# A change to a kernel

A Trainium2 kernel in raw Bass. Each change is traced through the code before it is run; then its result is given, and at the end why.

## The inputs

From the reference program:

~~~python
D_MODEL = 1024
BATCH = 1
SEQ = 256
DEPTH = 1
DEC_BATCH = 8
DEC_SEQ = 8
PAST_LEN = 2048
PAGE_SIZE = 128
W_LRU = D_MODEL
N_LRU_BLOCKS = 8
LRU_BLOCK = W_LRU // N_LRU_BLOCKS
CONV_WIDTH = 4
LRU_C = 8.0
RWKV_HEAD = 64
N_RWKV_HEADS = D_MODEL // RWKV_HEAD
W_RWKV = N_RWKV_HEADS * RWKV_HEAD
LORA_W = 64
LORA_A = 64
LORA_G = 160
RWKV_COLS = 3 * W_RWKV + LORA_W + LORA_A + LORA_G
GN_EPS = 64e-5
IN_COLS = 2 * W_LRU + RWKV_COLS + 2 * D_MODEL
N_GROUPS = 4
EXPERTS_PER_GROUP = 8
N_EXPERTS = N_GROUPS * EXPERTS_PER_GROUP
D_EXPERT = 256
TOP_K_INNER = 2
NORM_EPS = 1e-6
kernel_name = 'hawk_rwkv7_hier_moe_step'
~~~

The reference program's inputs, by name, type and shape:

~~~text
x_prompt: float32 [1, 256, 1024]
x_sample: float32 [8, 8, 1024]
state_conv: float32 [1, 8, 3, 1024]
state_lru: float32 [1, 8, 1024]
state_shift: float32 [1, 8, 3360]
state_wkv: float32 [1, 8, 16, 64, 64]
norm1: float32 [1, 1024]
w_in: float32 [1, 1024, 7456]
conv_w: float32 [1, 4, 1024]
conv_b: float32 [1, 1024]
lru_wx: float32 [1, 8, 128, 128]
lru_bx: float32 [1, 1024]
lru_wa: float32 [1, 8, 128, 128]
lru_ba: float32 [1, 1024]
lru_a_param: float32 [1, 1024]
rwkv_mu: float32 [1, 3360]
rwkv_w0: float32 [1, 1024]
rwkv_w2: float32 [1, 64, 1024]
rwkv_a0: float32 [1, 1024]
rwkv_a2: float32 [1, 64, 1024]
rwkv_g2: float32 [1, 160, 1024]
rwkv_k_k: float32 [1, 1024]
rwkv_k_a: float32 [1, 1024]
rwkv_r_k: float32 [1, 16, 64]
rwkv_ln_w: float32 [1, 1024]
rwkv_ln_b: float32 [1, 1024]
w_out: float32 [1, 1024, 1024]
norm2: float32 [1, 1024]
router_group: float32 [1, 1024, 4]
router_group_b: float32 [1, 4]
router_expert: float32 [1, 1024, 32]
router_expert_b: float32 [1, 32]
exp_gate: float32 [1, 32, 1024, 256]
exp_up: float32 [1, 32, 1024, 256]
exp_down: float32 [1, 32, 256, 1024]
final_norm: float32 [1024]
~~~

## The kernel

This version passes the check below. Parts that the changes do not touch are left out, as marked.

~~~python
from contextlib import ExitStack
import concourse.bass as bass
from concourse import mybir
F32 = mybir.dt.float32
I32 = mybir.dt.int32
U32 = mybir.dt.uint32
ALU = mybir.AluOpType
ACT = mybir.ActivationFunctionType
AX = mybir.AxisListType
P = 128
D = 1024
KC = D // P
# ... lines 13 to 15 left out
N = NPROMPT + NSAMPLE
# ... lines 17 to 22 left out
RWKV = 3 * D + 64 + 64 + 160
# ... lines 24 to 27 left out
NG, NE_G, NE, DE = 4, 8, 32, 256
CAP = 64
NOV = (2 * N) // (CAP + 1)
QROWS = 512
RING = 6
EMPTY = 4096
COL = {"lx": 0, "ly": D, "r": 2 * D, "k": 3 * D, "v": 4 * D, "gl": 2 * D + RWKV, "gr": 3 * D + RWKV}
# ... lines 35 to 40 left out
        self.order, self.before = order, [x[1] for x in before]
# ... lines 42 to 52 left out
LAST = Products(OWN[:2] + [(f"rows{g}", "a") for g in range(6)] + OWN[2:3] + [("rows6", "a"), ("rows7", "a")] + OWN[3:], AHEAD.order)
# ... lines 54 to 60 left out
for _n, _w in (("ident", 128), ("misc", 4), ("blk", 128), ("blkmean", 128), ("maskp", 128), ("masks", 128), ("lev", 6 * 64),
               ("m0", N), ("m1", N), ("tri", 128), ("ones", 128), ("bm", 8), ("i64", 64), ("e64", 32), ("g4", 4), ("g8", 8),
               ("j9", NOV), ("j64", CAP), ("k64", NE + NOV + 1), ("half01", 1)):
# ... lines 64 to 67 left out
def make_consts():
# ... lines 69 to 74 left out
    put("ident", (r == q) * 1.0)
# ... lines 76 to 96 left out
    put("e64", np.tile(np.arange(NE) * CAP + 1, (P, 1)))
    put("g4", np.tile(NG - np.arange(NG), (P, 1)))
    put("g8", np.tile(NE_G - np.arange(NE_G), (P, 1)))
    put("j9", np.tile(np.arange(NOV), (P, 1)))
    put("misc", np.tile([[-0.5 * E_M05, GN_EPS, EPS, 1.0]], (P, 1)))
    put("j64", np.tile(np.arange(CAP) + 1, (P, 1)))
    put("k64", np.tile(np.arange(NE + NOV + 1) * CAP + 0.5, (P, 1)))
    put("half01", (r >= CAP) * 1.0)
    tok = np.arange(P)[:, None] + P * np.arange(3)[None]
    ids = (np.concatenate([tok, tok + QROWS], 1) - EMPTY).astype(np.float32)
    return c, ids
class Chain:
    def __init__(self, eng, sem, i=0, per=0, before=0):
        self.eng, self.sem, self.base, self.n = eng, sem, (i * per + before if per else 0), 0
    def go(self, ins):
        ins.then_inc(self.sem, 1)
        self.n += 1
    def wait(self):
        self.eng.wait_ge(self.sem, self.base + self.n)
    def step(self, ins):
        self.go(ins)
        self.wait()
# ... lines 119 to 121 left out
def hawk_rwkv7_moe(nc, a, o):
    ctx = ExitStack()
    with ctx:
        def sb(name, shape, dt=F32):
            return ctx.enter_context(nc.sbuf_tensor(name, shape, dt))
        sems = {}
        def S(name):
            if name not in sems:
                sems[name] = ctx.enter_context(nc.semaphore("s_" + name))
            return sems[name]
        bank = [ctx.enter_context(nc.psum_tensor(f"bank{j}", [P, 512], F32)) for j in range(8)]
# ... lines 133 to 135 left out
        ident, blk = C("ident"), C("blk")
# ... lines 137 to 142 left out
        n2 = sb("n2", [P, KC])
# ... lines 144 to 160 left out
        scratch2 = sb("scratch2", [P, 3 * D])
        xt = scratch2[:, :].rearrange("p (t d) -> p t d", t=3)
        scratch = sb("scratch", [P, 4096])
        xn = scratch[:, 0:3 * D].rearrange("p (t d) -> p t d", t=3)
        strows = scratch[0:32, 3 * D:4 * D]
# ... lines 166 to 216 left out
        def stacked(n, rows=slice(0, P), swap=0):
            c = bk_at + P * n + CH * swap
            return vecs[rows, c:c + P]
# ... lines 220 to 255 left out
        mflat = merged[:].rearrange("p k n -> p (k n)")
        wo = [wall[:, j * D:j * D + D] for j in range(7)] + [vecs[:, 8192:8192 + D]]
        x1 = wkv[:, 0:3 * D].rearrange("p (t d) -> p t d", t=3)
        xn2 = wkv[:, 3 * D:6 * D].rearrange("p (t d) -> p t d", t=3)
        x1h, xn2h = x1[:, 2, 0:512], xn2[:, 2, 0:512]
        ONE_HOT, ON_CHIP = 2, 2
        disp = wkv[:, 2560:2560 + 3 * ONE_HOT * CAP].rearrange("p (t e s) -> p t e s", t=3, e=ONE_HOT)
        fnh = scratch3[:, D:D + 512]
# ... lines 264 to 266 left out
        wdn = [scratch2[:, 0:2048], wall[:, 4096:6144], wkv[:, 3 * D:3 * D + 2048], xflat[:, 0:2048], None]
        dn_parts = {4: [wkv[:, 5 * D:6 * D], mflat[:, 2048:2560], xflat[:, 2048:2560]],
                    5: [wall[:, 6144:7168], wkv[:, 2560:3072], wkv[:, 6144:6656]]}
        def down(b, j, d):
            if b == RING:
                return once_dn[2 * j + d]
            if b < 4:
                return wdn[b][:, D * j + 512 * d:D * j + 512 * d + 512]
# ... lines 275 to 278 left out
            if b == RING:
                return once_gu[:, :, k, :] if k < KC - 1 else once_k7
            return shared[k // 4][:, 0:2048].rearrange("p (g k f) -> p g k f", g=2, k=4)[:, :, k % 4, :]
        once = sb("once", [P, 2 * (KC - 1) * DE])
        once_gu = once[:].rearrange("p (g k f) -> p g k f", g=2, k=KC - 1)
        spent = consts[:, CONST["blk"][0]:CONST["m1"][1]]
        once_k7 = spent[:, 0:512].rearrange("p (g f) -> p g f", g=2)
        once_dn = [spent[:, 512:1024], spent[:, 1024:1536], rtb[:], lasts[:, 0:512]]
        def buf(e):
            return e if e <= RING else (e - RING - 1) % RING
        def use(e):
            return 1 if e <= RING else (e - RING - 1) // RING + 2
        def held_by(e):
            return e - RING if use(e) > 2 else e - RING - 1
# ... lines 293 to 299 stand in the diff
        th, hh, hT = (vecs[:, 9216 + 128 * j:9344 + 128 * j] for j in range(3))
        ya = [wall[:, 0:3 * D].rearrange("p (t d) -> p t d", t=3), scratch[:, 0:3 * D].rearrange("p (t d) -> p t d", t=3)]
        late = consts[:, CONST["blk"][0]:CONST["m1"][1]]
        slotT = [late[:, 256 * t:256 * t + 256].rearrange("p (e c) -> p e c", e=ON_CHIP) for t in range(2)]
        slotT.append(late[:, 512:640].rearrange("p (e c) -> p e c", e=ON_CHIP))
        dup = late[:, 640:1408].rearrange("p (t e c) -> p t e c", t=3, e=ON_CHIP)
        fnb = consts[:, CONST["blk"][0] + 640:CONST["blk"][0] + 640 + D]
        gate2 = [vrows, vT]
        fb = [bank[j] for j in (0, 1, 2, 5, 4)]
        sl2, ge, ge2 = (sb(n, [P, 3 * ON_CHIP]).rearrange("p (t e) -> p t e", t=3) for n in ("sl2", "ge", "ge2"))
        rw = sb("rw", [P, KC, NG + NE])
        rb = sb("rb", [P, NG + NE])
        lg = sb("lg", [P, 3, NG + NE])
        r1 = sb("r1", [P, 3, 24])
        dg, cg, ohg = sb("dg", [P, 3, NG]), sb("cg", [P, 3, NG]), sb("ohg", [P, 3, NG])
        le, leg, cand = sb("le", [P, 3, NE_G, NG]), sb("leg", [P, 3, NE_G]), sb("cand", [P, 3, NE_G])
        oh = [sb("oh1", [P, 3, NE_G]), sb("oh2", [P, 3, NE_G])]
        OH = [wkv[:, 6656 + 96 * q:6752 + 96 * q].rearrange("p (t g e) -> p t g e", t=3, g=NG) for q in range(2)]
        Mk, slot = sb("Mk", [P, 3, NE]), sb("slot", [P, 3, NE])
        cnt, xe, incl, exb = (sb(n, [P, NE]) for n in ("cnt", "xe", "incl", "exb"))
        le9 = vecs[0:1, 8192:8192 + NOV * NE].rearrange("p (j e) -> p j e", j=NOV)
        ovf = sb("ovf", [1, 16])
        ovi = sb("ovi", [1, 16], I32)
        ids = sb("ids_sb", [P, 6])
        sl6, dv6 = sb("sl6", [P, 6]), sb("dv6", [P, 6])
# ... lines 325 to 332 stand in the diff
        yhalf = ybuf.rearrange("r (h f) -> (r h) f", h=2)
        assert at[0] <= 6848 and taken_to[0] <= 2080 and taken_to[1] <= 2144, (at, taken_to)
        block = ctx.enter_context(nc.Block())
        def vcol(name, i, j=0):
            return vT[:, bass.ds(i + (VEC[name] + j), 1)]
        def tpbank(L, name):
            return bank[L.bank(name)][:, 0:N]
        def tp_ready(eng, L, i, name):
            eng.wait_ge(S("tp"), L.made(i, name))
        def taken(eng, L, i, name):
            e, n = L.taken(i, L.names.index(name))
            eng.wait_ge(S("taken_" + e), n)
        def seq(ap, at, pad, a0, a1):
            return ap[:, at:at + NB * (pad + TB)].rearrange("p (b t) -> p b t", b=NB)[:, :, a0:a1]
# ... lines 347 to 359 left out
        def _(sp):
# ... lines 361 to 363 left out
            sp.dma_start(wbuf["lx"][:], w_in[:, :, 5 * D:5 * D + 128]).then_inc(S("w_lx"), 16)
            sp.dma_start(wbuf["ly"][:], w_in[:, :, 5 * D + 128:5 * D + 256]).then_inc(S("w_ly"), 16)
# ... lines 366 to 368 left out
            sp.dma_start(wbuf["gl"][:, :, 0:32], w_in[:, :, 5 * D + 256:5 * D + 288]).then_inc(S("w_gl"), 16)
# ... lines 370 to 373 left out
            def next_loads(i, p):
                if i is not None:
                    free(i, "za")
                for dst, src in small:
                    sp.dma_start(dst, src[:, bass.ds(p * P, P)]).then_inc(S("w2a2_in"), 16)
                if i is not None:
                    free(i, "lx")
                for n in ("r", "k", "v", "lx"):
                    src = w_in[:, :, bass.ds(p * P + COL[n], P)]
                    if i is None and n == "lx":
# ... lines 384 to 390 left out
            def own_loads(i, first):
                for n in ["ly", "gl", "gr"]:
                    src = w_in[:, :, bass.ds(i * P + COL[n], P)]
# ... lines 394 to 396 left out
                    if n == "ly":
                        if not first:
                            sp.wait_ge(S("s0t"), i)
                        for h in range(2):
                            for x in range(2):
                                src = heads[h, x, :, :, bass.ds(i, 1), :].rearrange("v b q k -> v b (q k)")
                                sp.dma_start(s0raw[at64(x), :, HEAD * h:HEAD * h + HEAD], src).then_inc(S("s0_in"), 16)
                for j, name in enumerate(("lru_wx", "lru_wa")):
                    src = a[name][0].rearrange("n d e -> d n e")[:, bass.ds(i, 1), :].rearrange("d n e -> d (n e)")
                    sp.dma_start(wxa[:, j, :], src).then_inc(S("wxa_in"), 16)
                for dst, src in lora:
                    src = src[:, bass.ds(i * P, P)]
# ... lines 409 to 417 left out
            def gu_src(name, e):
                return a[name][0].rearrange("e (p k) f -> p e (k f)", k=KC)[:, bass.ds(e, 1), :].rearrange("p e x -> p (e x)")
            def dn_src(e):
                return a["exp_down"][0].rearrange("e (j p) d -> p e j d", p=P)[:, bass.ds(e, 1)].rearrange("p e j d -> p (e j) d")
            def load_gu(b, e):
                for g, name in enumerate(("exp_gate", "exp_up")):
                    if b < 5:
                        sp.dma_start(wgu[b][:, g].rearrange("p k f -> p (k f)"), gu_src(name, e)).then_inc(S(f"ewg{b}"), 16)
                    else:
                        for x in range(2):
                            sp.dma_start(shared[x][:, D * g:D * g + D], gu_src(name, e)[:, D * x:D * x + D]).then_inc(S("ewg5"), 16)
# ... lines 429 to 445 left out
            def load_dn(b, e, parts=(0, 1, 2)):
                if b < 4:
                    sp.dma_start(wdn[b].rearrange("p (j d) -> p j d", j=2), dn_src(e)).then_inc(S(f"ewd{b}"), 16)
                else:
                    for x in parts:
                        t, (j, c0, c1) = dn_parts[b][x], ((0, 0, D), (1, 0, 512), (1, 512, D))[x]
# ... lines 452 to 471 left out
            sp.wait_ge(S("xn2d"), 64)
# ... lines 473 to 479 left out
            def next_gu(e):
                sp.wait_ge(S("gu"), held_by(e) + 1)
                load_gu(buf(e), e)
            def next_dn(e):
                sp.wait_ge(S("dn"), held_by(e) + 1)
                load_dn(buf(e), e)
# ... lines 486 to 495 left out
            n_ov = sp.value_load(ovi[0:1, NOV:NOV + 1], min_val=0, max_val=NOV)
            with sp.If(n_ov > 0):
                with sp.Fori(0, NOV) as j:
                    e = sp.value_load(ovi[0:1, bass.ds(j, 1)], min_val=0, max_val=NE - 1)
# ... lines 500 to 502 left out
                sp.wait_ge(S("y_out0"), 8 * (NE - ON_CHIP) + 16 * NOV)
            sp.wait_ge(S("gu"), max(LAST_OF[2], LAST_OF[4]) + 1)
            for j in range(2):
                sp.wait_ge(S(f"y_out{j}"), 8 * (NE - ON_CHIP))
            for q in range(2):
                for t in range(2):
                    sp.dma_start(ya[q][:, t, :], ybuf[QROWS * q + t * P:QROWS * q + t * P + P, :]).then_inc(S(f"ya{q}{t}"), 16)
                for h in range(2):
                    src = ybuf[QROWS * q + NPROMPT:QROWS * q + N, 512 * h:512 * h + 512]
# ... lines 512 to 520 left out
        def _(pool):
            for name, key in VECTORS[7:]:
                pool.dma_start(vec_rows(name), vec_src(name, key)).then_inc(S("pool_dma"), 16)
            pool.dma_start(ids[:], a["ids"]).then_inc(S("rt_in"), 16)
            pool.dma_start(rw[:, :, 0:NG], a["router_group"][0].rearrange("(k p) g -> p k g", p=P)).then_inc(S("rt_in"), 16)
            pool.dma_start(rw[:, :, NG:], a["router_expert"][0].rearrange("(k p) g -> p k g", p=P)).then_inc(S("rt_in"), 16)
            pool.dma_start(n2[:], a["norm2"].rearrange("o (p k) -> p (o k)", k=KC)).then_inc(S("rt_in"), 16)
            pool.dma_start(rb[:, 0:NG], a["router_group_b"].broadcast_to([P, NG])).then_inc(S("rt_in"), 16)
            pool.dma_start(rb[:, NG:], a["router_expert_b"].broadcast_to([P, NE])).then_inc(S("rt_in"), 16)
            pool.wait_ge(S("first_in"), 16)
            pool.wait_ge(S("merged"), 1)
            for q in range(2):
                for j in range(N // 64):
                    pool.dma_start(ybuf[QROWS * q + 64 * j:QROWS * q + 64 * j + 64, :].rearrange("r (n c) -> r n c", c=64),
                                   ident[0:64, None, 64:128].broadcast_to([64, D // 64, 64])).then_inc(S("pool_dma"), 16)
# ... lines 536 to 557 stand in the diff
            def carry(cell):
                nc.gpsimd.tensor_tensor(ovf[0:1, cell:cell + 1], misc[0:1, 0:1], misc[0:1, 0:1], ALU.add).then_inc(S("o_idx"), 1)
            n_ov = pool.value_load(ovi[0:1, NOV:NOV + 1], min_val=0, max_val=NOV)
            with pool.If(n_ov > 0):
                with pool.Fori(0, NOV) as j:
# ... lines 563 to 573 stand in the diff
                pool.wait_ge(S("y_out0"), 8 * (NE - ON_CHIP) + 16 * NOV)
        @block.tensor
        def _(pe):
            mm, tr = nc.tensor.matmul, nc.tensor.transpose
            pe.wait_ge(S("first_in"), 16)
            pe.wait_ge(S("vec_in"), 16 * 7)
            pe.wait_ge(S("pool_dma"), 16 * 6)
            tr(bank[0][:, 0:128], vrows[:], ident).then_inc(S("vecT"), 1)
            for j in range(6):
                t, (_, n) = j // 2, TILES[j // 2]
                b = bank[3 + j % 4]
                pe.wait_ge(S("xn"), t + 1)
                if j >= 4:
                    pe.wait_ge(S("xnT"), j - 3)
# ... lines 588 to 591 left out
            def states():
                pe.wait_ge(S("st_in"), 16 * 7)
                for c in range(KC):
                    tr(bank[2][:, 32 * c:32 * c + 32], strows[:, c * P:c * P + P], ident[0:32, 0:32])
                for c in range(NMU):
                    w = min(P, RWKV - c * P)
                    tr(bank[1][0:w, 8 * c:8 * c + 8], shrows[:, c * P:c * P + w], ident[0:8, 0:8])
                tr(bank[2][:, 256:256 + NMU + KC], murows[0:NMU + KC, :], ident[0:NMU + KC, 0:NMU + KC]).then_inc(S("vecT"), 1)
# ... lines 600 to 608 left out
            def unread(b, n):
                for _ in range(n):
                    mm(b, ident, ident[:, None, :].broadcast_to([P, b.shape[1] // P, P]), start=True, stop=True)
            def room(L, i, name):
                j = L.names.index(name) - 2
                if j < 0 and L is not AHEAD:
# ... lines 615 to 641 left out
            def turn(i, first, last):
# ... lines 643 to 647 left out
                def own(u, e):
                    b = bank[2 + u % 2] if u < 4 else bank[7 if e else 4]
                    rows, cols = place(u, e)
                    c, n = 256 * (u // 2) + 128 * e if u < 4 else 0, cols.start // CH
                    return mm(b[:, c:c + 128], stacked(n, rows, e if u == 4 else 0), ar[rows, 0:2, cols], start=True, stop=True)
# ... lines 653 to 660 left out
                for j in range(2):
# ... lines 662 to 665 left out
                    for e in range(2):
                        tr(b[:, 128 * e:128 * e + 128], stacked(2 * j + e), ident)
                    tr(b[:, 384:512], vm[:, 128 - c0:256 - c0], ident)
                    tr(b[:, 256:384], ar[:, 0, c0:c0 + 128], ident).then_inc(S("tm_ps"), 1)
                def samples():
                    pe.wait_ge(S("am"), i * 3 + 3)
                    for h in range(2):
                        unit = ident[:, at64(h)]
# ... lines 674 to 679 left out
                    for b in range(4):
                        q = tr(bank[4][:, 128 * b:128 * b + 128], s0raw[:, b, :], ident)
                    q.then_inc(S("s0t"), 1)
                def ahead(n, half, needs):
# ... lines 684 to 687 left out
                    else:
                        rows(2 * "rkv".index(n) + half)
# ... lines 690 to 692 left out
                def rows(g):
                    room(L, i, f"rows{g}")
                    for c in range(*ROWS[g]):
                        w, at = min(P, RWKV - c * P), P * (c - ROWS[g][0])
                        q = tr(bank[L.bank(f"rows{g}")][0:9, at:at + w], lastP[0:w, c, :], ident[0:w, 0:w])
# ... lines 698 to 740 left out
                if last:
                    rows(6)
                    rows(7)
# ... lines 744 to 790 left out
                def from_state(c):
# ... lines 792 to 797 left out
                    mm(bank[5][:, 128 * c:128 * c + 128], ident, St, start=True, stop=False, skip_group_check=True)
# ... lines 799 to 816 left out
                for c in range(1, NCH):
# ... lines 818 to 821 left out
                    if c == 1:
# ... lines 823 to 825 left out
                        for h in range(2):
                            q = mm(bank[7][at64(h), 256:N], ysm[:, 1].rearrange("p b t -> p (b t)"), ident[:, at64(h)],
# ... lines 828 to 852 left out
                tr(bank[4][:, 0:128], Sst[:, NCH - 1, :], ident)
                pe.wait_ge(S("supd"), i + 1)
                for b in range(4):
                    q = tr(bank[7][:, 128 * b:128 * b + 128], s1T[:, 2 * b:2 * b + 2, :].rearrange("p b v -> p (b v)"), ident)
# ... lines 857 to 892 left out
            def x2(t):
                n = TILES[t][1]
                pe.wait_ge(S("x1r"), t + 1)
                if t == 2:
                    pe.wait_ge(S("xn2T"), 3)
                    for c in range(4):
                        q = tr(bank[7][:, c * P:c * P + P], x1h[:, c * P:c * P + P], ident)
                    q.then_inc(S("x2T_ps"), 1)
                    return
                for j in range(2):
                    if t:
                        pe.wait_ge(S("xn2T"), 2 * t + j - 1)
                    for c in range(4):
                        d = (4 * j + c) * P
                        q = tr(bank[0 if j else 7][:, c * P:c * P + n], x1[0:n, t, d:d + P], ident[0:n, 0:n])
# ... lines 908 to 916 left out
            for c in range(KC):
                q = tr(bank[1 if c < 4 else 5][0:36, 128 * (c % 4):128 * (c % 4) + 128], lastL[:, c, :], ident)
# ... lines 919 to 955 left out
            for k in range(KC):
                c = P * (k % 4)
                q = tr(bank[1 if k < 4 else 4][:, c:c + P], xg01[:, k:D:KC], ident)
                if k % 4 == 3:
                    q.then_inc(S("gT_ps"), 1)
            def places():
                pe.wait_ge(S("hot"), 1)
                for c in range(6):
                    n = TILES[c % 3][1]
                    for x in range(2):
                        q = mm(bank[1][at64(x), 0:NE + NOV], cell[0:n, c, :], which[0:n, c, :], start=(c == 0), stop=(c == 5),
                               skip_group_check=True)
                q.then_inc(S("idx_ps"), 1)
            def T(b, src, top):
                r = at64(1 if top else 0)
# ... lines 971 to 978 stand in the diff
                return q
            def DN(b, w):
                for j in range(2):
# ... lines 982 to 989 stand in the diff
                else:
# ... lines 991 to 1003 stand in the diff
            def dn(e):
                pe.wait_ge(S("hT"), e + 1)
                landed(e, "d")
                if e >= 2:
                    pe.wait_ge(S("ye"), e - 1)
                DN(bank[6 + e % 2], buf(e)).then_inc(S("dn"), 1)
            def slot_rows(part):
                if part == 0:
                    pe.wait_ge(S("dup"), 1)
                    for t in range(2):
                        for x in range(ON_CHIP):
                            q = tr(bank[5][:, 256 * t + 128 * x:256 * t + 128 * x + 128], dup[:, t, x, :], ident)
                else:
                    pe.wait_ge(S("late"), 1)
                    for x in range(ON_CHIP):
                        q = tr(bank[5][:, 64 * x:64 * x + 64], dup[0:64, 2, x, :], ident[0:64, 0:64])
                q.then_inc(S("late_ps"), 1)
            def final_gains(part):
                if part:
                    pe.wait_ge(S("late"), 3)
                for c in range(4):
                    r = NMU + KC + 4 * part + c
                    q = mm(bank[5][:, P * c:P * c + P], ident[0:NROWS, r:r + 1].broadcast_to([NROWS, P]), murows[:], start=True, stop=True)
                q.then_inc(S("late_ps"), 1)
            def hot_out(x):
                pe.wait_ge(S("ye"), NE - ON_CHIP + 1 + x)
                for t in range(3):
                    for d in range(2):
                        b = fb[2 * t + d][:] if t < 2 else fb[4][at64(d), :]
                        q = mm(b, slotT[t][at64(d), x, :], ye[at64(d), x, :], start=(x == 0), stop=(x == 1 and t < 2), skip_group_check=True)
                    if x == 1 and t < 2:
                        q.then_inc(S("fin_ps"), 1)
            up(0)
            places()
            up(1)
            turn_h(0)
            dn(0)
# ... lines 1041 to 1051 stand in the diff
                if e in (10, 12):
                    slot_rows(e // 2 - 5)
                if e == 14:
                    pe.wait_ge(S("late"), 2)
                    final_gains(0)
                if e == 16:
                    final_gains(1)
            dn(NE - 1)
            pe.wait_ge(S("late"), 4)
            hot_out(0)
            hot_out(1)
            pe.wait_ge(S("ov"), 1)
            n_ov = pe.value_load(ovi[0:1, NOV:NOV + 1], min_val=0, max_val=NOV)
            with pe.If(n_ov > 0):
                with pe.Fori(0, NOV) as j:
# ... lines 1067 to 1073 stand in the diff
                    mm(bank[6][:, 0:128], ident, ident, start=True, stop=True)
                    GU(bank[3], xgT[:, 0], 0).then_inc(S("gu"), 1)
                    pe.wait_ge(S("h"), j + (NE + 1))
                    tr(bank[3][:, 256:384], hh, ident).then_inc(S("hT_ps"), 1)
                    pe.wait_ge(S("hT"), j + (NE + 1))
                    mm(bank[6][:, 0:128], ident, ident, start=True, stop=True)
                    DN(bank[6], 0).then_inc(S("dn"), 1)
            for q in range(2):
                pe.wait_ge(S(f"ya{q}2"), 32)
                last = mm(fb[4][:], gate2[q][:], ya[q][:, 2, 0:512], start=False, stop=(q == 1), skip_group_check=True)
            last.then_inc(S("fin_ps"), 1)
            both_halves(9)
        @block.scalar
        def _(act):
# ... lines 1088 to 1098 left out
            for t, (_, n) in enumerate(TILES):
# ... lines 1100 to 1102 left out
                A(rowst[0:n, 3 + t:4 + t], rowst[0:n, t:t + 1], ACT.Sqrt, bias=misc[0:n, 2:3], scale=1.0 / D).then_inc(S("rms"), 1)
# ... lines 1104 to 1118 left out
            def evac_pad(L, i, name, buf, pad):
                tp_ready(act, L, i, name)
                A(buf[:, pad:pad + 256], tpbank(L, name)[:, 0:256], ACT.Copy)
                A(seq(buf, pad + 256, pad, pad, pad + TB), s88(tpbank(L, name)[:, 256:N]), ACT.Copy).then_inc(S("taken_a"), 1)
# ... lines 1123 to 1132 left out
            def rate_in(L, i, p):
                tp_ready(act, L, i, "zw")
                if L is AHEAD:
                    act.wait_ge(S("dve_pre"), 9)
                A(tw[:], tpbank(L, "zw"), ACT.Tanh, bias=half[:, bass.ds(p, 1)], scale=0.5).then_inc(S("taken_a"), 1)
            def rate(L, i, p):
                tp_ready(act, L, i, "za")
                A(ta[:], tpbank(L, "za"), ACT.Tanh, bias=half[:, bass.ds(p + 8, 1)], scale=0.5).then_inc(S("taken_a"), 1)
            def key(p):
                act.wait_ge(S("mixed"), p * 3 + 5)
                A(kk2[:], km[:], ACT.Square, scale=vT[:, bass.ds(p + VEC["k_k"], 1)]).then_inc(S("kk2"), 1)
            def rows(L, i, g):
                c0, w = P * ROWS[g][0], min(P * ROWS[g][1], RWKV) - P * ROWS[g][0]
                tp_ready(act, L, i, f"rows{g}")
                dst = rowP[0][:, c0:c0 + w] if g < 5 else rowP[1][:, c0 - NROW0:c0 - NROW0 + w]
                A(dst, bank[L.bank(f"rows{g}")][0:9, 0:w], ACT.Copy).then_inc(S("taken_a"), 1)
# ... lines 1149 to 1151 left out
            def turn(i, first, last):
# ... lines 1153 to 1182 left out
                if last:
                    for g in range(6):
                        rows(L, i, g)
# ... lines 1186 to 1193 left out
                if last:
                    rows(L, i, 6)
                    rows(L, i, 7)
# ... lines 1197 to 1201 left out
                A(tgx[:], tpbank(L, "gx"), ACT.Tanh, bias=half[:, bass.ds(i + 16, 1)], scale=0.5).then_inc(S("taken_a"), 1)
                tp_ready(act, L, i, "ga")
                A(tga[:], tpbank(L, "ga"), ACT.Tanh, bias=half[:, bass.ds(i + 24, 1)], scale=0.5).then_inc(S("taken_a"), 1)
                taken(act, L, i, "ga")
                A(la[:], tga[:], ACT.Exp, bias=ls4[:, bass.ds(i, 1)], scale=ls4[:, bass.ds(i, 1)])
                A(lth[:], tga[:], ACT.Tanh, bias=ls4[:, bass.ds(i, 1)], scale=ls4[:, bass.ds(i, 1)]).then_inc(S("la"), 1)
# ... lines 1208 to 1248 left out
                act.dma_start(o["wkv_p"][0, 0].rearrange("(q h) v k -> q (h v) k", h=2)[bass.ds(i, 1)]
                              .rearrange("q p k -> (q p) k"), so_p[:]).then_inc(S("wkv_out"), 16)
                for h in range(2):
                    for x in range(2):
                        act.dma_start(o["wkv_s"][0].rearrange("(b x) (q h) v k -> h x v b q k", h=2, x=2)[h, x, :, :, bass.ds(i, 1), :]
# ... lines 1254 to 1274 left out
            def root(t, k):
                n = TILES[t][1]
                if t == 2:
                    act.wait_ge(S("sum2"), k)
                    A(rowst[:, 5:6], bank[1][:, 0:1], ACT.Sqrt, bias=misc[:, 2:3], scale=1.0 / D).then_inc(S("rms"), 1)
                    return
                act.wait_ge(S("sumsq"), 3 * k + t + 1)
                A(rowst[0:n, 3 + t:4 + t], rowst[0:n, t:t + 1], ACT.Sqrt, bias=misc[0:n, 2:3], scale=1.0 / D).then_inc(S("rms"), 1)
# ... lines 1283 to 1311 left out
            for t in range(2):
                act.wait_ge(S("xn2"), t + 1)
                act.dma_start(xn2d[t * P:t * P + P, :], xn2[:, t, :]).then_inc(S("xn2d"), 16)
            act.wait_ge(S("xn2"), 3)
            for h in range(2):
                act.dma_start(xn2d[NPROMPT:N, 512 * h:512 * h + 512], xn2h[at64(h), :]).then_inc(S("xn2d"), 16)
# ... lines 1318 to 1324 left out
            for e in range(NE):
                act.wait_ge(S("gu"), e + 1)
# ... lines 1327 to 1342 left out
            n_ov = act.value_load(ovi[0:1, NOV:NOV + 1], min_val=0, max_val=NOV)
            with act.If(n_ov > 0):
                with act.Fori(0, NOV) as j:
                    act.wait_ge(S("gu"), j + (NE + 1))
# ... lines 1347 to 1356 left out
        def _(dve):
            TT, TS, STT, CP = nc.vector.tensor_tensor, nc.vector.tensor_scalar, nc.vector.scalar_tensor_tensor, nc.vector.tensor_copy
# ... lines 1359 to 1371 left out
            def by_row(t):
# ... lines 1373 to 1375 left out
                TS(rstd[0:n, t, 0:n], ident[0:n, 0:n], rowst[0:n, 6 + t:7 + t], None, MUL).then_inc(S("xn"), 1)
# ... lines 1377 to 1385 left out
            CP(vT[:], bank[0][:, 0:128]).then_inc(S("vecc"), 1)
# ... lines 1387 to 1392 left out
            for j, n in enumerate(("w0", "a0", "lru_bx", "lru_ba")):
                ch.go(TS(half[:, 8 * j:8 * j + 8], vT[:, VEC[n]:VEC[n] + 8], 0.5, None, MUL))
            dve.wait_ge(S("lsa"), 3)
            ch.step(STT(lst[:, 0, :], vT[:, VEC["a_param"]:VEC["a_param"] + 8], 0.0, lst[:, 2, :], MIN, SUB))
            ch.go(TS(ls4[:], lst[:, 0, :], 4.0, None, MUL))
            dve.wait_ge(S("vecT"), 2)
            ch.go(CP(shT[:, 0:26, :], bank[1][:, 0:208].rearrange("p (c b) -> p c b", b=8)))
            ch.go(CP(shT[0:32, 26, :], bank[1][0:32, 208:216]))
            ch.go(CP(cvT[:], bank[2][:, 0:256].rearrange("p (c b) -> p c b", b=32)))
            ch.step(CP(muT[:], bank[2][:, 256:256 + NMU + KC]))
            def mix(ch, buf, w, chunk, out, fin=None, backwards=False):
                cc = chunk if not isinstance(chunk, int) else chunk
                ch.go(CP(seq(buf, 257, 1, 0, 1)[0:w].rearrange("p b t -> p t b"), shT[0:w, bass.ds(cc, 1), :]))
                ch.go(CP(lastP[0:w, bass.ds(cc, 1), 0:1], buf[0:w, None, 256:257]))
                ch.step(CP(lastP[0:w, bass.ds(cc, 1), 1:9], seq(buf, 257, 1, 8, 9)[0:w].rearrange("p b t -> p t b")))
                ch.step(TT(dif[0:w, :], buf[0:w, 0:328], buf[0:w, 1:329], SUB))
                m = muT[0:w, bass.ds(cc, 1)]
                if backwards:
                    ch.go(STT(vm_last, chunks(dif[:, 0:256]), m, chunks(buf[:, 1:257]), MUL, ADD))
                else:
                    ch.go(STT(out[:, 0:256], dif[0:w, 0:256], m, buf[0:w, 1:257], MUL, ADD))
                q = STT(s88(out[:, 256:N]), dif[0:w, 256:328].rearrange("p (b t) -> p b t", b=NB)[:, :, 1:9], m,
                        seq(buf, 257, 1, 1, 9)[0:w], MUL, ADD)
# ... lines 1416 to 1422 left out
            for j in range(3):
                q = CP(rowst[:, 9 + j:10 + j], misc[:, 3:4])
                q.then_inc(S("mixed" if j else "pre_mix"), 1)
            CP(rowst[:, 8:9], misc[:, 3:4]).then_inc(S("mixed"), 1)
            dve.wait_ge(S("lwt"), 1)
            ch.go(TS(lw[:, 1, :], lw[:, 1, :], 0.5, 0.5, MUL, ADD))
            TS(lw[0:32, 2, :], lw[0:32, 2, :], 0.5, 0.5, MUL, ADD).then_inc(S("lw"), 1)
# ... lines 1430 to 1433 left out
            def key(ch, p):
                ch.go(TS(kk[:], km[:], vcol("k_k", p), None, MUL))
            def decays(ch, L, i):
                taken(dve, L, i, "zw")
                ch.step(TS(tw[:], tw[:], 1.0, None, ADD))
                nc.vector.tensor_tensor_scan(wsh[:], C("m0"), tw[:], 0.0, MUL, ADD).then_inc(S("cum"), 1)
            def rates(ch, L, i, p):
                taken(dve, L, i, "za")
                ch.step(TS(ta[:], ta[:], 0.5, 0.5, MUL, ADD))
                ch.step(TS(kp[:], ta[:], 1.0, vcol("k_a", p), SUB, MUL))
# ... lines 1444 to 1449 left out
            def norm2(L, i):
                tp_ready(dve, L, i, "ss")
                TS(nrm[:], tpbank(L, "ss"), 1e-24, None, MAX).then_inc(S("taken_d"), 1)
# ... lines 1453 to 1461 left out
            def totals(ch):
                ch.go(CP(ends[:, 0:4], dec[:, CH - 1:256:CH]))
                ch.go(CP(ends[:, 4:12], dec[:, 256 + TB - 1:N:TB]))
                TT(ar[:, 1, :], rm[:], dec[:], MUL).then_inc(S("ops"), 1)
            def lru_end(L, i, p):
# ... lines 1467 to 1469 left out
                ch.go(CP(lastL[:, bass.ds(p, 1), 27:36], hbuf[:, None, 255:N:TB]))
# ... lines 1471 to 1474 left out
            def gn_end(ch, L, i, p, part):
# ... lines 1476 to 1480 left out
                elif part == 1:
                    ch.wait()
                    step(TT(yc[:], yc[:], gns[:], MUL))
                    ch.go(TS(yc[:], yc[:], vcol("ln_w", p), vcol("ln_b", p), MUL, ADD))
                else:
# ... lines 1486 to 1488 left out
                    TT(merged[:, bass.ds(p, 1), :], yc[:, None, :], lruo[:, None, :], ADD).then_inc(S("merged"), 1)
                    assert ch.n == DVE_TAIL, ch.n
            def turn(i, first, last):
# ... lines 1492 to 1523 left out
                step(TS(ysq[:], ysq[:], 0.044715, 1.0, MUL, ADD))
# ... lines 1525 to 1544 left out
                go(CP(seq(pad3, 259, 3, 0, 3), cvT[:, bass.ds(i, 1), 0:24].rearrange("p o (b j) -> p (o b) j", j=3)))
                go(CP(lastL[:, bass.ds(i, 1), 0:3], pad3[:, None, 256:259]))
                step(CP(lastL[:, bass.ds(i, 1), 3:27].rearrange("p o (b j) -> p (o b) j", j=3), seq(pad3, 259, 3, 8, 11)))
                step(TS(cacc[:, 0:344], pad3[:, 0:344], vcol("conv_w", i), vcol("conv_b", i), MUL, ADD))
# ... lines 1549 to 1577 left out
                CP(W5[:], bank[2][:, 0:4 * BLK].rearrange("p (u c) -> p u c", c=BLK)).then_inc(S("lvW"), 1)
# ... lines 1579 to 1583 left out
                for e in range(2):
                    r = diag(e, 0)
                    q = CP(Yd[r, 0:4, e, cols5(1)], bank[3][r, 0:4 * BLK].rearrange("p (u c) -> p u c", c=BLK))
# ... lines 1587 to 1594 left out
                step(TS(lm[:], lth[:], -1.0, 1.0, MUL, ADD))
# ... lines 1596 to 1598 left out
                TS(lm[:], lm[:], 1e-34, None, MAX).then_inc(S("m2"), 1)
# ... lines 1600 to 1614 left out
                go(CP(yT[:, 0:256], bank[3][:, 0:256]))
# ... lines 1616 to 1634 left out
                step(TT(fix[:], la[:, 256:N:TB], cvT[:, bass.ds(i, 1), 24:32].rearrange("p o b -> p (o b)"), MUL))
# ... lines 1636 to 1662 left out
            EQ, GE, GT, LE = ALU.is_equal, ALU.is_ge, ALU.is_gt, ALU.is_le
# ... lines 1664 to 1669 left out
            def plain(t):
                dst, x = (xn2h, x1h) if t == 2 else (xn2[:, t, :], x1[:, t, :])
                TS(dst, x, rowst[:, 6 + t:7 + t], None, MUL).then_inc(S("xn2"), 1)
            def scale(t, gains, sem):
                x = x1h if t == 2 else x1[:, t, :]
                STT(x, x, rowst[:, 6 + t:7 + t], gains, MUL, MUL).then_inc(S(sem), 1)
# ... lines 1676 to 1721 left out
            step(STT(first, bank[6][:, 0:96].rearrange("p (t e) -> p t e", t=3)[:, :, 0:ONE_HOT], 1.0, Mk[:, :, 0:ONE_HOT], ADD, MUL))
            TT(disp, first[:, :, :, None].broadcast_to([P, 3, ONE_HOT, CAP]),
               C("j64")[:, None, None, :].broadcast_to([P, 3, ONE_HOT, CAP]), EQ).then_inc(S("disp"), 1)
            go(CP(slot[:], bank[6][:, 0:96].rearrange("p (t e) -> p t e", t=3)))
            go(STT(sl2, bank[6][:, 0:96].rearrange("p (t e) -> p t e", t=3)[:, :, NE - ON_CHIP:], 1.0, Mk[:, :, NE - ON_CHIP:], ADD, MUL))
            step(CP(cnt[:], bank[6][:, 96:128]))
            step(TS(xe[:], cnt[:], CAP + 0.5, None, GT))
            for j in range(2, (N - 1) // CAP + 1):
                step(STT(xe[:], cnt[:], CAP * j + 0.5, xe[:], GT, ADD))
            step(nc.vector.tensor_tensor_scan(incl[:], C("ones")[:, 0:32], xe[:], 0.0, MUL, ADD))
            step(TT(exb[:], incl[:], xe[:], SUB))
            step(TS(exb[:], exb[:], float(CAP), float((NE - 1) * CAP + 1), MUL, ADD))
            step(TT(exb[:], exb[:], C("e64"), SUB))
            OH_S = le[:].rearrange("p t e g -> p t (e g)")
            step(TS(OH_S, slot[:], CAP - 0.5, None, GT))
# ... lines 1737 to 1743 left out
            step(TT(over, sl6[:, :, None].broadcast_to([P, 6, NE + NOV + 1]), C("k64")[:, None, :].broadcast_to([P, 6, NE + NOV + 1]), GE))
            go(TT(which, over[:, :, 0:NE + NOV], over[:, :, 1:NE + NOV + 1], SUB))
            step(RED(dv6[:, :, None], over[:, :, 1:NE + NOV + 1], AX.X, ADD))
            step(STT(dv6[:], dv6[:], -float(CAP), sl6[:], MUL, ADD))
            dve.wait_ge(S("rt_in"), 16 * 6)
            step(TT(which, which, ids[:, :, None].broadcast_to([P, 6, NE + NOV]), MUL))
            TT(cell, dv6[:, :, None].broadcast_to([P, 6, CAP]), C("j64")[:, None, :].broadcast_to([P, 6, CAP]), EQ).then_inc(S("hot"), 1)
            for j in range(2):
                dve.wait_ge(S("gT_ps"), j + 1)
                for b in range(2):
                    q = TT(xgT[:, b, 4 * j:4 * j + 4, :], bank[4 if j else 1][:].rearrange("p (k b s) -> p k b s", k=4, b=2)[:, :, b, :],
                           n2[:, 4 * j:4 * j + 4, None].broadcast_to([P, 4, CAP]), MUL)
                q.then_inc(S("gT"), 1)
            step(TT(le9, incl[0:1, None, :].broadcast_to([1, NOV, NE]), C("j9")[0:1, :, None].broadcast_to([1, NOV, NE]), LE))
            step(RED(ovf[:, 0:NOV], le9, AX.X, ADD))
            go(TS(ovf[:, 0:NOV], ovf[:, 0:NOV], NE - 1.0, None, MIN))
            step(CP(ovf[:, NOV:NOV + 1], incl[0:1, 31:32]))
# ... lines 1761 to 1769 stand in the diff
                dve.wait_ge(S("gexp"), 2)
                step(RED(col(3), dg[:], AX.X, ADD))
                step(TS(col(4), col(7), 1.0, None, ADD))
                step(TT(col(4), col(4), col(3), MUL))
                step(nc.vector.reciprocal(col(8), col(4)))
                step(TT(col(9), col(8), col(7), MUL))
            def slots():
                mine = [OH[q].rearrange("p t g e -> p t (g e)")[:, :, NE - ON_CHIP:] for q in range(2)]
                go(TT(ge, mine[0], r1[:, :, 8:9].broadcast_to([P, 3, ON_CHIP]), MUL))
                step(TT(ge2, mine[1], r1[:, :, 9:10].broadcast_to([P, 3, ON_CHIP]), MUL))
                go(TT(ge, ge, ge2, ADD))
                for q in range(2):
                    go(TS(gate2[q][:], ident, r1[:, 2, 8 + q:9 + q], None, MUL))
                for t in range(3):
                    go(TT(dup[:, t].rearrange("p e (d s) -> p e d s", d=2), sl2[:, t, :, None, None].broadcast_to([P, ON_CHIP, 2, CAP]),
                          C("j64")[:, None, None, :].broadcast_to([P, ON_CHIP, 2, CAP]), EQ))
                ch.wait()
                for t in range(3):
                    q = TT(dup[:, t], dup[:, t], ge[:, t, :, None].broadcast_to([P, ON_CHIP, 2 * CAP]), MUL)
                    if t < 2:
                        go(q)
                q.then_inc(S("dup"), 1)
            def slot_columns(part):
                dve.wait_ge(S("late_ps"), part + 1)
                if part == 0:
                    CP(late[:, 0:512], bank[5][:]).then_inc(S("late"), 1)
                else:
                    CP(late[:, 512:640], bank[5][:, 0:128]).then_inc(S("late"), 1)
            def outputs(e):
                dve.wait_ge(S("dn"), e + 1)
# ... lines 1800 to 1809 stand in the diff
                if e:
                    dve.wait_ge(S("hT_ps"), e)
# ... lines 1812 to 1821 stand in the diff
                    slot_columns((e - 11) // 2)
            outputs(NE - 1)
            dve.wait_ge(S("ov"), 1)
            n_ov = dve.value_load(ovi[0:1, NOV:NOV + 1], min_val=0, max_val=NOV)
            with dve.If(n_ov > 0):
                with dve.Fori(0, NOV) as j:
                    dve.wait_ge(S("gT_ps"), j + (NE + 1))
                    TT(xgT[:, 0], bank[7][:].rearrange("p (k s) -> p k s", k=KC), n2[:, :, None].broadcast_to([P, KC, CAP]), MUL).then_inc(S("gT"), 1)
                    dve.wait_ge(S("th"), j + (NE + 1))
                    STT(th, th, 1.0, bank[3][:, 0:128], ADD, MUL).then_inc(S("thg"), 1)
                    dve.wait_ge(S("thg"), j + (NE + 1))
                    STT(hh, th, 0.5, bank[3][:, 128:256], MUL, MUL).then_inc(S("h"), 1)
                    dve.wait_ge(S("dn"), j + (NE + 1))
                    dve.wait_ge(S("y_out0"), j * 16 + 8 * (NE - ON_CHIP))
                    CP(ye[:, 0, :], bank[6][:]).then_inc(S("ye"), 1)
# ... lines 1837 to 1881 left out
~~~

## The check

Each version is built for the chip and then run in the instruction-level simulator with its race detector on. The run must end, and the outputs must be finite and agree with the reference within bounds. A version can fail by a data race, a semaphore race, a deadlock, NaN or inf, wrong values, a read of memory that it has not written, or a refusal by the build. The simulator fills memory that was never written with NaN and refuses most reads of bytes that still belong to an earlier tile.

## Change 1, to the kernel above

~~~diff
--- before.py
+++ after.py
@@ -293,7 +293,7 @@
         LAST_OF = {buf(e): e for e in range(NE)}
         def signals(b, what):
             return (64 if b == 5 else 32) if what == "g" else (48 if b >= 4 else 16)
-        xg = [mflat[CAP * (j // 2):CAP * (j // 2) + CAP, D * (j % 2):D * (j % 2) + D] for j in range(4)]
+        xg = [mflat[:, D * j:D * j + D] for j in range(2)]
         xg01 = mflat[:, 0:D]
         xgT = scratch2[:, 2048:3072].rearrange("p (b k s) -> p b k s", b=2, k=KC)
         ye = vecs[:, 8192:9216].rearrange("p (b d) -> p b d", b=2)
@@ -325,8 +325,8 @@
         over = mflat[:, 1024:1024 + 6 * (NE + NOV + 1)].rearrange("p (q e) -> p q e", q=6)
         which = mflat[:, 1280:1280 + 6 * (NE + NOV)].rearrange("p (q e) -> p q e", q=6)
         cell = mflat[:, 1536:1536 + 6 * CAP].rearrange("p (q s) -> p q s", q=6)
-        rowf, tokf = sb("rowf", [P, NE + NOV]), sb("tokf", [CAP, NE + NOV])
-        gidx, sidx = sb("gidx", [CAP, NE + NOV], U32), sb("sidx", [P, NE + NOV], U32)
+        rowf, tokf = sb("rowf", [P, NE + NOV]), sb("tokf", [P, NE + NOV])
+        gidx, sidx = sb("gidx", [P, NE // 2 + NOV], U32), sb("sidx", [P, NE + NOV], U32)
         gidxo, sidxo = sb("gidxo", [CAP, 1], U32), sb("sidxo", [P, 1], U32)
         xn2d = nc.dram_tensor("xn2d", (N, D), F32, kind="Internal").ap()
         ybuf = nc.dram_tensor("ybuf", (2 * QROWS, D), F32, kind="Internal").ap()
@@ -536,22 +536,26 @@
             pool.wait_ge(S("pool_dma"), 16 * 6 + 32 * (N // 64))
             pool.wait_ge(S("idx"), 1)
             pool.wait_ge(S("xn2d"), 64)
-            def gather(j, e, sem):
-                pool.indirect_dma_start(xg[j], None, xn2d, bass.IndirectOffsetOnAxis(ap=e, axis=0), bounds_check=N - 1,
+            def gather(rows, e, sem):
+                pool.indirect_dma_start(rows, None, xn2d, bass.IndirectOffsetOnAxis(ap=e, axis=0), bounds_check=N - 1,
                                         oob_is_err=False).then_inc(S(sem), 16)
             def scatter(b, e):
                 pool.indirect_dma_start(yhalf, bass.IndirectOffsetOnAxis(ap=e, axis=0), ye[:, b, :], None,
                                         bounds_check=4 * QROWS - 1, oob_is_err=False).then_inc(S(f"y_out{b}"), 16)
-            for e in range(NE - ON_CHIP + 6):
-                if ONE_HOT <= e < NE:
-                    if e >= ONE_HOT + 4:
-                        pool.wait_ge(S("gT_ps"), e - 3)
-                    gather(e % 4, gidx[:, e:e + 1], f"xg{e % 4}")
-                if e >= 6:
-                    if e == 6:
-                        pool.wait_ge(S("idx"), 2)
-                    pool.wait_ge(S("ye"), e - 5)
-                    scatter(e % 2, sidx[:, e - 6:e - 5])
+            def scatters(e):
+                if e == 0:
+                    pool.wait_ge(S("idx"), 2)
+                for x in range(2):
+                    pool.wait_ge(S("ye"), e + x + 1)
+                    scatter(x, sidx[:, e + x:e + x + 1])
+            for p in range(1, NE // 2):
+                if p >= 3:
+                    pool.wait_ge(S("gT_ps"), 2 * (p - 1))
+                gather(xg[p % 2], gidx[:, p:p + 1], f"xg{p % 2}")
+                if p >= 4:
+                    scatters(2 * (p - 4))
+            for e in range(NE - 8, NE - ON_CHIP, 2):
+                scatters(e)
             pool.wait_ge(S("ov"), 1)
             for j in range(2):
                 pool.wait_ge(S(f"y_out{j}"), 8 * (NE - ON_CHIP))
@@ -563,11 +567,11 @@
                     pool.wait_ge(S("gT_ps"), j + NE)
                     pool.wait_ge(S("y_out0"), j * 16 + 8 * (NE - ON_CHIP))
                     carry(12)
-                    nc.gpsimd.tensor_copy(gidxo[:], gidx[:, bass.ds(j + NE, 1)]).then_inc(S("o_idx"), 1)
+                    nc.gpsimd.tensor_copy(gidxo[:], gidx[0:CAP, bass.ds(j + NE // 2, 1)]).then_inc(S("o_idx"), 1)
                     nc.gpsimd.tensor_copy(sidxo[:], sidx[:, bass.ds(j + NE, 1)]).then_inc(S("o_idx"), 1)
                     pool.wait_ge(S("o_idx"), j * 5 + 3)
                     carry(13)
-                    gather(0, gidxo[:, 0:1], "xg0")
+                    gather(xg[0][0:CAP, :], gidxo[:, 0:1], "xg0")
                     pool.wait_ge(S("ye"), j + (NE + 1))
                     carry(14)
                     scatter(0, sidxo[:, 0:1])
@@ -971,8 +975,10 @@
                 for k in range(KC):
                     q = tr(b[:, CAP * k:CAP * k + CAP], src[:, k:D:KC], ident[r, r])
                 return q
-            def GU(b, xT, w):
+            def GU(b, xT, w, e=None):
                 for k in range(KC):
+                    if e is not None and k % 4 == 0:
+                        pe.wait_ge(S("gT"), e // 2 * 2 + 1 + k // 4)
                     for f in range(2):
                         q = mm(b[64 * f:64 * f + 64, 0:256], xT[:, k, :], gate_up(w, k)[:, :, 128 * f:128 * f + 128],
                                start=(k == 0), stop=(k == KC - 1))
@@ -982,8 +988,6 @@
                     for d in range(2):
                         q = mm(b[64 * d:64 * d + 64, :], hT[:, 64 * j:64 * j + 64], down(w, j, d), start=(j == 0), stop=(j == 1))
                 return q
-            def rows_in(e):
-                return 16 * (e // 4 + (1 if e % 4 >= ONE_HOT else 0))
             def landed(e, what):
                 if e == RING:
                     pe.wait_ge(S("ew6"), 16 * 8)
@@ -991,13 +995,16 @@
                     pe.wait_ge(S(f"ew{what}{buf(e)}"), signals(buf(e), what) * use(e))
             def up(e):
                 landed(e, "g")
-                pe.wait_ge(S("gT"), max(e + 1, ONE_HOT))
                 if e >= 2:
                     pe.wait_ge(S("h"), e - 1)
-                GU(bank[2 + e % 2], xgT[:, e % 2], buf(e)).then_inc(S("gu"), 1)
-            def turn_rows(e):
-                pe.wait_ge(S(f"xg{e % 4}"), rows_in(e))
-                T(bank[e % 2], xg[e % 4], e % 4 >= 2).then_inc(S("gT_ps"), 1)
+                GU(bank[2 + e % 2], xgT[:, e % 2], buf(e), e).then_inc(S("gu"), 1)
+            def turn_rows(p):
+                pe.wait_ge(S(f"xg{p % 2}"), 16 * ((p + 1) // 2))
+                for k in range(KC):
+                    c = P * (k % 4)
+                    q = tr(bank[k // 4][:, c:c + P], xg[p % 2][:, k:D:KC], ident)
+                    if k % 4 == 3:
+                        q.then_inc(S("gT_ps"), 1)
             def turn_h(e):
                 pe.wait_ge(S("h"), e + 1)
                 tr(bank[4][:, 0:128], hh, ident).then_inc(S("hT_ps"), 1)
@@ -1041,11 +1048,11 @@
             turn_h(1)
             dn(1)
             pe.wait_ge(S("idx"), 1)
-            turn_rows(2)
+            turn_rows(1)
             for e in range(2, NE):
                 up(e)
-                if e + 1 < NE:
-                    turn_rows(e + 1)
+                if e % 2 == 0 and e + 2 < NE:
+                    turn_rows(e // 2 + 1)
                 if e > 2:
                     dn(e - 1)
                 turn_h(e)
@@ -1067,7 +1074,7 @@
                     pe.wait_ge(S("xg0"), j * 16 + 16 * (NE // 4))
                     pe.wait_ge(S("ye"), j + NE)
                     mm(bank[6][:, 0:128], ident, ident, start=True, stop=True)
-                    T(bank[7], xg[0], False).then_inc(S("gT_ps"), 1)
+                    T(bank[7], xg[0][0:CAP, :], False).then_inc(S("gT_ps"), 1)
                     pe.wait_ge(S("ewg0"), j * 32 + 32 * (use(LAST_OF[0]) + 1))
                     pe.wait_ge(S("ewd0"), j * 16 + 16 * (use(LAST_OF[0]) + 1))
                     pe.wait_ge(S("gT"), j + (NE + 1))
@@ -1761,9 +1768,11 @@
             CP(ovi[:, 0:NOV + 1], ovf[:, 0:NOV + 1]).then_inc(S("ov"), 1)
             dve.wait_ge(S("idx_ps"), 1)
             step(TS(rowf[:], bank[1][:, 0:NE + NOV], float(EMPTY), None, ADD))
-            step(TS(tokf[:], rowf[0:CAP, :], QROWS - 0.5, -float(QROWS), GE, MUL))
-            step(TT(tokf[:], tokf[:], rowf[0:CAP, :], ADD))
-            CP(gidx[:], tokf[:]).then_inc(S("idx"), 1)
+            step(TS(tokf[:], rowf[:], QROWS - 0.5, -float(QROWS), GE, MUL))
+            step(TT(tokf[:], tokf[:], rowf[:], ADD))
+            CP(gidx[0:CAP, 0:NE // 2], tokf[0:CAP, 0:NE:2])
+            CP(gidx[0:CAP, NE // 2:], tokf[0:CAP, NE:])
+            CP(gidx[CAP:P, 0:NE // 2], tokf[CAP:P, 1:NE:2]).then_inc(S("idx"), 1)
             def gates():
                 step(TS(rowf[:], rowf[:], 2.0, C("half01"), MUL, ADD))
                 CP(sidx[:], rowf[:]).then_inc(S("idx"), 1)
@@ -1800,10 +1809,14 @@
                 if e >= 2:
                     dve.wait_ge(S(f"y_out{e % 2}"), 16 * (e // 2))
                 CP(ye[:, e % 2, :], bank[6 + e % 2][:]).then_inc(S("ye"), 1)
-            def gained(bank_cols, e):
-                dve.wait_ge(S("gT_ps"), e + 1)
-                TT(xgT[:, e % 2], bank_cols.rearrange("p (k s) -> p k s", k=KC), n2[:, :, None].broadcast_to([P, KC, CAP]), MUL).then_inc(S("gT"), 1)
+            def gained(p, j, b):
+                dve.wait_ge(S("gT_ps"), 2 * p + j + 1)
+                TT(xgT[:, 0:2, 4 * j:4 * j + 4, :].rearrange("p b k s -> p k b s"), b[:].rearrange("p (k b s) -> p k b s", k=4, b=2),
+                   n2[:, 4 * j:4 * j + 4, None, None].broadcast_to([P, 4, 2, CAP]), MUL).then_inc(S("gT"), 1)
             for e in range(NE):
+                if e % 2 and 1 < e < NE - 1:
+                    dve.wait_ge(S("gu"), e + 1)
+                    gained(e // 2 + 1, 0, bank[0])
                 dve.wait_ge(S("th"), e + 1)
                 STT(th, th, 1.0, bank[2 + e % 2][:, 0:128], ADD, MUL).then_inc(S("thg"), 1)
                 dve.wait_ge(S("thg"), e + 1)
@@ -1812,10 +1825,13 @@
                 STT(hh, th, 0.5, bank[2 + e % 2][:, 128:256], MUL, MUL).then_inc(S("h"), 1)
                 if e == 1:
                     gates()
-                if 1 <= e < NE - 1:
-                    gained(bank[(e + 1) % 2][:], e + 1)
+                if e % 2 and 1 < e < NE - 1:
+                    gained(e // 2 + 1, 1, bank[1])
                 if e:
                     outputs(e - 1)
+                if e == 1:
+                    gained(1, 0, bank[0])
+                    gained(1, 1, bank[1])
                 if e == RING + 2:
                     slots()
                 if e in (11, 13):
~~~

### Trace

1. The diff, hunk by hunk.
 - `xg`: four 64-row buffers become two 128-row ones, `mflat[:, 0:1024]` and `mflat[:, 1024:2048]`.
 - `tokf` goes to [P, 41]; `gidx` to [P, 16+9=25].
 - Pool loop: one gather per expert pair p=1..15 on `xg{p%2}`, and scatters two at a time.
 - Pool overflow: `gidx[0:CAP, j+16]`, rows `xg[0][0:CAP, :]`.
 - PE: `GU` takes the `gT` waits; `rows_in` goes; `turn_rows(p)` fills banks 0 and 1 with two `gT_ps` increments.
 - PE loop and overflow: `turn_rows(1)` first, then one on each even e; overflow uses a 64-row `T`.
 - DVE: `tokf` on all partitions, three copies into `gidx`.
 - DVE: `gained(p, j, b)` writes half of `xgT` for both experts, and is called at other points.

2. Index contents. N=320, so NOV=640//65=9 and NE+NOV=41. `places` writes `bank[1][at64(x), 0:41]` for x=0 and 1, so rows 64..127 repeat slots 0..63. `rowf` already covered all P. `gidx[0:64, p]` takes column 2p and `gidx[64:128, p]` column 2p+1: 16 elements each, equal start partitions for source and destination. Columns 16..24 are written only on partitions 0..63. Gathers read p≤15 on all partitions; overflow reads columns 16..24 on `0:CAP`. No unwritten byte is read.

3. Does `idx`=1 cover the two copies without an increment? All three are on VectorE, which the Trainium skill's PSUM page gives as strict FIFO, and the increment is attached to the last. The kept code for pair 0 has the same form, two `TT` into `xgT` with `q.then_inc(S("gT"), 1)` on the second. Their input `tokf` is complete, since `step` waits. Covered.

4. What did the gather destinations hold? p=1 writes columns 1024..2047, over `over` (1024..1275), `which` (1280..1525) and `cell` (1536..1919). The last readers are the matmuls of `places`, which raise `idx_ps`; DVE waits on it before `idx`, and pool waits on `idx` before any gather. p=2 writes columns 0..1023, `xg01`, whose transposes come earlier on PE than `places`, and matmuls finish in program order. Rows skipped by the bounds check keep old data, as in the former buffers that tiled the same columns.

5. Gather counts. `gT_ps` stands at 2 after pair 0, and `turn_rows(p)` brings it to 2p+2. Gather p reuses the buffer of p-2, so it needs 2(p-2)+2=2(p-1), exactly the wait: p=3 asks 4, p=9 asks 16, p=15 asks 28. `turn_rows` waits 16*((p+1)//2): p=1 gives xg1 16, p=2 xg0 16, p=3 xg1 32, p=14 xg0 112, p=15 xg1 128. xg0 has gathers 2,4..14, seven, 112; overflow j=0 waits 16+... `j*16 + 16 * (NE // 4)` = 128, the eighth. Final `gT_ps` is 32, which fits overflow's `j + NE`.

6. Banks 0 and 1. `turn_rows(p)` runs in iteration e=2p-2 after `up(e)`, which waited for `gT` ≥ e//2*2+2 = 2p, that is both reads of pair p-1. So no write meets an old read. `gained(p, 0, bank[0])` waits for 2p+1, raised by the k=3 transpose, after which PE writes only bank 1; `gained(p, 1)` waits for 2p+2. For p=1, bank 1 was last read by the `rowf` step, before `idx`=1, on which PE waits. No collision.

7. `xgT` lifetime. `GU(e)` waits 2(e//2)+1 at k=0 and +2 at k=4: e=0 asks 1, 2; e=3 asks 3, 4; e=31 asks 31, 32. DVE produces 2 for pair 0 and 2 per pair for 15 pairs, 32 in all; overflow asks 33. Overwrite: at odd e DVE waits `gu` ≥ e+1 before writing pair e//2+1, so both readers of the old pair have finished. At e=1 there is no such wait before `gained(1, 0, bank[0])`; is GU(1) perhaps running? DVE there has already passed `th` ≥ 2, and ACT waits `gu` ≥ e+1 in its loop; also `gT_ps` ≥ 3 comes from transposes after GU(1) on PE. Closed. While DVE writes k=4..7 (columns 256..511 and 768..1023 of `xgT`), `up(e+1)` may read k=0..3 of b=0, columns 0..255. Disjoint.

8. Did dropping the `gT` ≥ 2 wait before `up(0)` expose bank 2? Between the two DVE increments only a wait on PE's own `gT_ps` and multiplies stand, so no other engine's read was covered by the second and not the first. `places` and `turn_h(0)` still follow the k=4 wait, so banks 1 and 4 are read out first.

9. Layout. The transpose of 128 rows of `xg[p%2][:, k:D:KC]` puts expert 2p in columns 0..63 and 2p+1 in 64..127 of each 128-column chunk; `(k b s)` reads them so, and the output view permutes to k, b, s. Shapes are [P,4,2,64] for all three operands, three free dims, as in the kept `dup` instruction. One input is PSUM and the other SBUF, which the PSUM page allows VectorE. A 128-row gather takes a [128,1] offset column.

10. Deadlock? Start: PE goes up(0), places, up(1), turn_h(0), dn(0), turn_h(1), dn(1), `turn_rows(1)`. DVE at e=1 raises `h`=2, does `gates` (`idx`=2) and outputs(0) before waiting `gT_ps` ≥ 3. PE needs `h`=2 and `hT` for those; the `hT` writer is in left-out lines, but DVE's printed part owes PE nothing more there. Pool's gathers 1 and 2 wait for neither `gT_ps` nor `ye`, so PE passes `turn_rows(1)`. Then up(2), `turn_rows(2)`.
 DVE at e=3 waits `gu`=4 and `gT_ps`=5; PE's up(3) needs `h` ≥ 2 and `gT` 4, both done. Then outputs(2) wants `y_out0`=16: pool p=4 needs `gT_ps`=6, given in PE's iteration 2, then `ye` 1 and 2, from outputs(0) and outputs(1). It passes.
 Middle, p=9: the gather needs `turn_rows(7)` (PE e=12); scatters(10) need `ye` 11 and 12, from DVE e=11 and 12. outputs(12) at DVE e=13 needs scatter 10, just given. PE needs gather 9 at e=16. No cycle.

11. Last trips. e=28 calls `turn_rows(15)`; e=30 fails `e+2 < NE`. DVE's last `gained` is at e=29 for pair 15. Pool p=15 scatters 22 and 23; the tail does 24..29. Each `y_out` ends at 15*16=240=8*30, what outputs(30), outputs(31) and the end waits require.

12. Forecast. No counted wait, bank or buffer failed. The riskiest new access is the overwrite of both halves of `xgT` by `gained`, closed by `dve.wait_ge(S("gu"), e + 1)`, with `gT_ps` for the first trip. The remaining risk is in left-out users of `gT` or `xg`. The version should pass.

Verdict before the run: it passes the check (chance of passing: 88 in 100).

### Result

The version passed the check. It also gave the right result on a Trainium2 chip.

## Why change 1 passed

A near version deadlocked:

~~~text
DeadlockException: Deadlock detected!
simulate(): machine quiescent with 10 timeline(s) still parked — deadlock:
  Core 0: PE waits for DVE, DVE waits for PE.
  The program has branches, so an instruction said to be still to come may never run.
  Core 0: PE is stuck at I-2419 (Matmult, kernel.py:1010): s_h (Sem222) is 1 and must be >= 2. DVE I-5519 (TensorScalarPtr, kernel.py:1825) would add 1, but comes 3 instructions after I-5514, where DVE is stuck; 31 more instructions would add to it.
[cut]
~~~

From that version to this one:

~~~diff
--- before.py
+++ after.py
@@ -1815,5 +1815,5 @@
                    n2[:, 4 * j:4 * j + 4, None, None].broadcast_to([P, 4, 2, CAP]), MUL).then_inc(S("gT"), 1)
             for e in range(NE):
-                if e % 2 and e < NE - 1:
+                if e % 2 and 1 < e < NE - 1:
                     dve.wait_ge(S("gu"), e + 1)
                     gained(e // 2 + 1, 0, bank[0])
@@ -1826,8 +1826,11 @@
                 if e == 1:
                     gates()
-                if e % 2 and e < NE - 1:
+                if e % 2 and 1 < e < NE - 1:
                     gained(e // 2 + 1, 1, bank[1])
                 if e:
                     outputs(e - 1)
+                if e == 1:
+                    gained(1, 0, bank[0])
+                    gained(1, 1, bank[1])
                 if e == RING + 2:
                     slots()
~~~

The easiest place to break was the start of the expert loop. PE issues `turn_h(1)`, which waits `h` ≥ 2, then `dn(1)`, and only then `turn_rows(1)`, whose transposes raise `gT_ps` from 2 to 3 and 4. The second `h` comes from DVE's `STT(hh, th, 0.5, ...)` at e=1, so DVE must issue it before any wait for `gT_ps` ≥ 3. The guard `if e % 2 and 1 < e < NE - 1` skips the early call at e=1, and `gained(1, 0, bank[0])` and `gained(1, 1, bank[1])` follow `outputs(0)`.

The near version lacked `1 <`, so at e=1 DVE called `gained(1, 0, bank[0])` first. Its message has PE at a matmult with `s_h` at 1, needing 2, and DVE at I-5514, three instructions before I-5519, which would raise it. I-5514 is likely the `gT_ps` ≥ 3 wait; the message does not name that semaphore. From e=3 the early call is safe: `turn_rows(2)` follows `up(2)`, ahead of `turn_h(3)`.

The rule comes from the code: a wait must not stand before the increment that its own producer needs.

The trace in hindsight. The forecast was right. Step 10 decided it: it puts `h`=2 and outputs(0) before DVE's `gT_ps` ≥ 3 wait, the order the near version broke. Step 12 instead ranked the `xgT` overwrite riskiest; step 7 closes that.

Step 6 is false for p=1: "`turn_rows(p)` runs in iteration e=2p-2" gives e=0, but `turn_rows(1)` stands after `dn(1)` and before `for e in range(2, NE)`. Its conclusion stands, since PE had already waited `rows_c` ≥ 2 for bank 0 and `idx` ≥ 1 for bank 1.

Step 10's "owes PE nothing more there" rested on the left-out `hT` writer, and step 7's `th` argument on left-out ACT lines, though its `gT_ps` argument does not need them. The pass settles the `hT` doubt in the simulator; the chip run gave the right result.

To carry over. When a loop's production is moved a step ahead of its consumer, run the first trip on both engines in program order: before each moved wait, check that its producer is not itself waiting for an increment that the waiting engine issues later.
